# Differential attention: per-head probability combine and the hand-off of prompt and sample rows from the Vector engine to TensorE transposes and ScalarE copies

A Trainium2 kernel in raw Bass, reviewed for correctness before it was run.

## The reference

~~~python
import math
import jax
import jax.numpy as jnp
from jax import lax
import numpy as np
D_MODEL = 2048
BATCH = 1
SEQ = 256
DEPTH = 1
DEC_BATCH = 1
DEC_SEQ = 64
PAST_LEN = 512
CHUNK = 64
Q_BLOCK = 128
EPS = 1e-6
NEG_INF = -1e30
D_FF = 5632
DA_HEADS = 8
DA_HALF = 64
DA_HEAD_DIM = 2 * DA_HALF
DA_WIDTH = DA_HEADS * DA_HEAD_DIM
MLA_HEADS = 8
Q_LORA = 512
KV_LORA = 256
QK_NOPE = 128
QK_ROPE = 64
QK_HEAD = QK_NOPE + QK_ROPE
V_HEAD = 128
MLA_WIDTH = MLA_HEADS * V_HEAD
MIX_WIDTH = DA_WIDTH + MLA_WIDTH
IN_COLS = 3 * DA_WIDTH + Q_LORA + KV_LORA + QK_ROPE
ROPE_THETA = 10000.0
kernel_name = "hymba_diffattn_mla_macaron_stream"
def _rmsnorm(x, g):
    xf = x.astype(jnp.float32)
    y = xf * lax.rsqrt(jnp.mean(xf * xf, axis=-1, keepdims=True) + EPS)
    return (y * g.astype(jnp.float32)).astype(x.dtype)
def _swiglu(x, w_gate, w_up, w_down):
    return (jax.nn.silu(x @ w_gate) * (x @ w_up)) @ w_down
def _alibi_slopes(n):
    return jnp.asarray(np.array([2.0 ** (-8.0 * (i + 1) / n) for i in range(n)], np.float32))
def _rope(x, pos):
    half = x.shape[-1] // 2
    inv = ROPE_THETA ** (-jnp.arange(half, dtype=jnp.float32) / half)
    ang = pos.astype(jnp.float32)[:, None] * inv[None, :]
    cos = jnp.cos(ang)[:, None, :]
    sin = jnp.sin(ang)[:, None, :]
    xf = x.astype(jnp.float32)
    x1, x2 = xf[..., :half], xf[..., half:]
    return jnp.concatenate([x1 * cos - x2 * sin, x1 * sin + x2 * cos], axis=-1).astype(x.dtype)
def _chunk_mask(qpos, kpos):
    return (kpos[None, :] // CHUNK) <= (qpos[:, None] // CHUNK)
def _diff_attn_core(q, qpos, k, v, kpos, lam, slopes):
    mask = _chunk_mask(qpos, kpos)
    dist = jnp.abs(qpos[:, None] - kpos[None, :]).astype(jnp.float32)
    bias = -slopes[:, None, None] * dist[None]
    scale = DA_HALF ** -0.5
    def probs(qa, ka):
        s = jnp.einsum("bqhd,bkhd->bhqk", qa, ka, preferred_element_type=jnp.float32) * scale + bias
        return jax.nn.softmax(jnp.where(mask, s, NEG_INF), axis=-1)
    a = probs(q[..., :DA_HALF], k[..., :DA_HALF]) - lam * probs(q[..., DA_HALF:], k[..., DA_HALF:])
    return jnp.einsum("bhqk,bkhd->bqhd", a.astype(v.dtype), v)
def _mla_core(q, qpos, k, v, kpos):
    mask = _chunk_mask(qpos, kpos)
    s = jnp.einsum("bqhd,bkhd->bhqk", q, k, preferred_element_type=jnp.float32) * (QK_HEAD ** -0.5)
    p = jax.nn.softmax(jnp.where(mask, s, NEG_INF), axis=-1)
    return jnp.einsum("bhqk,bkhd->bqhd", p.astype(v.dtype), v)
def _attend(fn, q, qpos, blocked):
    if not blocked:
        return fn(q, qpos)
    B, T = q.shape[0], q.shape[1]
    nb = T // Q_BLOCK
    qb = jnp.moveaxis(q.reshape((B, nb, Q_BLOCK) + q.shape[2:]), 1, 0)
    pb = qpos.reshape(nb, Q_BLOCK)
    out = lax.map(lambda a: fn(a[0], a[1]), (qb, pb))
    return jnp.moveaxis(out, 0, 1).reshape((B, T) + out.shape[3:])
def _token_mix(h, qpos, past, w_in, lq1, lk1, lq2, lk2, da_subln, q_norm, w_uq,
               kv_norm, w_ukv, w_out, layer_idx, blocked):
    B, T, _ = h.shape
    z = h @ w_in
    o1, o2, o3 = DA_WIDTH, 2 * DA_WIDTH, 3 * DA_WIDTH
    o4, o5 = o3 + Q_LORA, o3 + Q_LORA + KV_LORA
    da_q = z[..., :o1].reshape(B, T, DA_HEADS, DA_HEAD_DIM)
    da_k = z[..., o1:o2].reshape(B, T, DA_HEADS, DA_HEAD_DIM)
    da_v = z[..., o2:o3].reshape(B, T, DA_HEADS, DA_HEAD_DIM)
    c_q = z[..., o3:o4]
    c_kv = _rmsnorm(z[..., o4:o5], kv_norm)
    k_r = _rope(z[..., o5:][:, :, None, :], qpos)[:, :, 0, :]
    q_m = (_rmsnorm(c_q, q_norm) @ w_uq).reshape(B, T, MLA_HEADS, QK_HEAD)
    q_m = jnp.concatenate([q_m[..., :QK_NOPE], _rope(q_m[..., QK_NOPE:], qpos)], axis=-1)
    if past is None:
        k_all, v_all, ckv_all, kr_all = da_k, da_v, c_kv, k_r
        kpos = qpos
    else:
        ck, cv, cckv, ckr = past
        k_all = jnp.concatenate([ck, da_k], axis=1)
        v_all = jnp.concatenate([cv, da_v], axis=1)
        ckv_all = jnp.concatenate([cckv, c_kv], axis=1)
        kr_all = jnp.concatenate([ckr, k_r], axis=1)
        kpos = jnp.arange(ck.shape[1] + T, dtype=jnp.int32)
    Tk = k_all.shape[1]
    lam_init = 0.8 - 0.6 * math.exp(-0.3 * layer_idx)
    lam = (jnp.exp(jnp.sum(lq1.astype(jnp.float32) * lk1.astype(jnp.float32)))
           - jnp.exp(jnp.sum(lq2.astype(jnp.float32) * lk2.astype(jnp.float32))) + lam_init)
    slopes = _alibi_slopes(DA_HEADS)
    out_da = _attend(lambda qb, pb: _diff_attn_core(qb, pb, k_all, v_all, kpos, lam, slopes),
                     da_q, qpos, blocked)
    out_da = _rmsnorm(out_da, da_subln) * (1.0 - lam_init)
    kv = (ckv_all @ w_ukv).reshape(B, Tk, MLA_HEADS, QK_NOPE + V_HEAD)
    k_m = jnp.concatenate(
        [kv[..., :QK_NOPE], jnp.broadcast_to(kr_all[:, :, None, :], (B, Tk, MLA_HEADS, QK_ROPE))], axis=-1)
    v_m = kv[..., QK_NOPE:]
    out_mla = _attend(lambda qb, pb: _mla_core(qb, pb, k_m, v_m, kpos), q_m, qpos, blocked)
    merged = jnp.concatenate([out_da.reshape(B, T, DA_WIDTH), out_mla.reshape(B, T, MLA_WIDTH)], axis=-1)
    return merged @ w_out, (da_k, da_v, c_kv, k_r)
def _trunk(x, qpos, caches, w, blocked):
    (ffn1_norm, ffn1_w_gate, ffn1_w_up, ffn1_w_down, mix_norm, w_in,
     lq1, lk1, lq2, lk2, da_subln, q_norm, w_uq, kv_norm, w_ukv, w_out,
     ffn2_norm, ffn2_w_gate, ffn2_w_up, ffn2_w_down, final_norm) = w
    states = []
    for l in range(DEPTH):
        x = x + 0.5 * _swiglu(_rmsnorm(x, ffn1_norm[l]), ffn1_w_gate[l], ffn1_w_up[l], ffn1_w_down[l])
        past = None if caches is None else (caches[0][l], caches[1][l], caches[2][l], caches[3][l])
        y, st = _token_mix(_rmsnorm(x, mix_norm[l]), qpos, past, w_in[l], lq1[l], lk1[l], lq2[l], lk2[l],
                           da_subln[l], q_norm[l], w_uq[l], kv_norm[l], w_ukv[l], w_out[l], l, blocked)
        x = x + y
        x = x + 0.5 * _swiglu(_rmsnorm(x, ffn2_norm[l]), ffn2_w_gate[l], ffn2_w_up[l], ffn2_w_down[l])
        states.append(st)
    y = _rmsnorm(x, final_norm)
    new_state = tuple(jnp.stack([s[i] for s in states], axis=0) for i in range(4))
    return y, new_state
def setup_inputs(seed: int = 0) -> dict:
    key = jax.random.key(seed)
    ks = jax.random.split(key, 32)
    f32 = jnp.float32
    L = DEPTH
    def nrm(k, shape, scale=1.0):
        return jax.random.normal(k, shape, f32) * scale
    def gain(k, n):
        return 1.0 + 0.05 * nrm(k, (L, n))
    return {
        "x_prompt": nrm(ks[0], (BATCH, SEQ, D_MODEL)),
        "x_sample": nrm(ks[1], (DEC_BATCH, DEC_SEQ, D_MODEL)),
        "cache_da_k": nrm(ks[2], (L, DEC_BATCH, PAST_LEN, DA_HEADS, DA_HEAD_DIM)),
        "cache_da_v": nrm(ks[3], (L, DEC_BATCH, PAST_LEN, DA_HEADS, DA_HEAD_DIM)),
        "cache_mla_ckv": nrm(ks[4], (L, DEC_BATCH, PAST_LEN, KV_LORA)),
        "cache_mla_krope": nrm(ks[5], (L, DEC_BATCH, PAST_LEN, QK_ROPE)),
        "ffn1_norm": gain(ks[6], D_MODEL),
        "ffn1_w_gate": nrm(ks[7], (L, D_MODEL, D_FF), D_MODEL ** -0.5),
        "ffn1_w_up": nrm(ks[8], (L, D_MODEL, D_FF), D_MODEL ** -0.5),
        "ffn1_w_down": nrm(ks[9], (L, D_FF, D_MODEL), D_FF ** -0.5),
        "mix_norm": gain(ks[10], D_MODEL),
        "w_in": nrm(ks[11], (L, D_MODEL, IN_COLS), D_MODEL ** -0.5),
        "da_lambda_q1": nrm(ks[12], (L, DA_HALF), 0.1),
        "da_lambda_k1": nrm(ks[13], (L, DA_HALF), 0.1),
        "da_lambda_q2": nrm(ks[14], (L, DA_HALF), 0.1),
        "da_lambda_k2": nrm(ks[15], (L, DA_HALF), 0.1),
        "da_subln": gain(ks[16], DA_HEAD_DIM),
        "mla_q_norm": gain(ks[17], Q_LORA),
        "mla_w_uq": nrm(ks[18], (L, Q_LORA, MLA_HEADS * QK_HEAD), Q_LORA ** -0.5),
        "mla_kv_norm": gain(ks[19], KV_LORA),
        "mla_w_ukv": nrm(ks[20], (L, KV_LORA, MLA_HEADS * (QK_NOPE + V_HEAD)), KV_LORA ** -0.5),
        "w_out": nrm(ks[21], (L, MIX_WIDTH, D_MODEL), MIX_WIDTH ** -0.5),
        "ffn2_norm": gain(ks[22], D_MODEL),
        "ffn2_w_gate": nrm(ks[23], (L, D_MODEL, D_FF), D_MODEL ** -0.5),
        "ffn2_w_up": nrm(ks[24], (L, D_MODEL, D_FF), D_MODEL ** -0.5),
        "ffn2_w_down": nrm(ks[25], (L, D_FF, D_MODEL), D_FF ** -0.5),
        "final_norm": 1.0 + 0.05 * nrm(ks[26], (D_MODEL,)),
    }
def reference(x_prompt, x_sample, cache_da_k, cache_da_v, cache_mla_ckv, cache_mla_krope,
              ffn1_norm, ffn1_w_gate, ffn1_w_up, ffn1_w_down, mix_norm, w_in,
              da_lambda_q1, da_lambda_k1, da_lambda_q2, da_lambda_k2, da_subln,
              mla_q_norm, mla_w_uq, mla_kv_norm, mla_w_ukv, w_out,
              ffn2_norm, ffn2_w_gate, ffn2_w_up, ffn2_w_down, final_norm):
    w = (ffn1_norm, ffn1_w_gate, ffn1_w_up, ffn1_w_down, mix_norm, w_in,
         da_lambda_q1, da_lambda_k1, da_lambda_q2, da_lambda_k2, da_subln,
         mla_q_norm, mla_w_uq, mla_kv_norm, mla_w_ukv, w_out,
         ffn2_norm, ffn2_w_gate, ffn2_w_up, ffn2_w_down, final_norm)
    pos_p = jnp.arange(x_prompt.shape[1], dtype=jnp.int32)
    y_prompt, st_p = _trunk(x_prompt, pos_p, None, w, True)
    past_len = cache_da_k.shape[2]
    pos_s = past_len + jnp.arange(x_sample.shape[1], dtype=jnp.int32)
    y_sample, st_s = _trunk(x_sample, pos_s,
                            (cache_da_k, cache_da_v, cache_mla_ckv, cache_mla_krope), w, False)
    new_da_k_p, new_da_v_p, new_ckv_p, new_kr_p = st_p
    new_da_k_s, new_da_v_s, new_ckv_s, new_kr_s = st_s
    return (y_prompt, y_sample, new_da_k_p, new_da_v_p, new_ckv_p, new_kr_p,
            new_da_k_s, new_da_v_s, new_ckv_s, new_kr_s)
_drawn_inputs = setup_inputs
def setup_inputs(seed=0):
    import zlib
    import numpy as np
    out = dict(_drawn_inputs(seed))
    spreads = {}
    factors = {'cache_mla_krope': 2.711, 'da_lambda_q2': 8.0, 'mla_q_norm': 8.0, 'ffn2_norm': 3.25}
    for name, (base, spread) in spreads.items():
        noise = np.random.default_rng([zlib.crc32(name.encode()), seed]).standard_normal(out[name].shape)
        drawn = base * np.exp(spread * noise) if base else spread * noise
        out[name] = jnp.asarray(drawn.astype(out[name].dtype))
    for name, factor in factors.items():
        out[name] = (out[name] * factor).astype(out[name].dtype)
    return out
~~~

## The kernel before

This version passed the check below.

Parts that the change does not touch are left out, as marked.

~~~python
from contextlib import ExitStack
import numpy as np
import concourse.bass as bass
from concourse import mybir
F32 = mybir.dt.float32
F32R = mybir.dt.float32r
ALU = mybir.AluOpType
ACT = mybir.ActivationFunctionType
AX_X = mybir.AxisListType.X
P = 128
D = 2048
KT = D // P
SEQ = 256
DEC = 64
T = SEQ + DEC
PAST = 512
CHUNK = 64
KEYS = PAST + DEC
F = 5632
UC = 512
UK = 4
PARTS = F // UC
HEADS = 8
DH = 128
HALF = 64
QL = 512
KVL = 256
ROPE = 64
QKH = DH + ROPE
ROPE_THETA = 10000.0
EPS = 1e-6
LAM_INIT = 0.2
JOB_CC, JOB_CTOK, JOB_KV = 20, 23, 26
DA_SCALE = HALF ** -0.5
MLA_SCALE = QKH ** -0.5
NEG = -1e30
BIG = 1e30
SLOPES = [2.0 ** (-8.0 * (i + 1) / HEADS) for i in range(HEADS)]
HB = 4
RAW_SLOTS = 4
SPLIT_SLOTS = 2
TOK = [(0, P), (P, P), (SEQ, DEC)]
NTOK = T + PAST
Y_JOBS = [(j, t, r0, rows) for j in range(4) for t, (r0, rows) in enumerate(TOK)]
C_ID, C_STACK, C_SWAP = 0, 128, 192
C_COS, C_SIN, C_DIST, C_DISTS, C_ALL = 320, 640, 960, 1344, 1920
G_F1, G_MIX, G_F2, G_FIN, G_SUB, G_Q, G_KV, G_ALL = 0, 16, 32, 48, 64, 65, 69, 71
FFN_UNITS, FFN_GROUPS = 12 * PARTS, 6 * PARTS
U_Z = FFN_UNITS
U_OA = U_Z + 32
U_UQ = U_OA + 4
U_OA2 = U_UQ + 3
U_UKV = (U_OA2 + 2, U_OA2 + 4)
U_OA3 = (U_OA2 + 3, U_OA2 + 5)
U_OB = U_OA2 + 6
U_F2 = U_OB + 8
U_END = U_F2 + FFN_UNITS
GR_Z = FFN_GROUPS
GR_OA = GR_Z + 8
GR_UQ = GR_OA + 2
GR_ROPE = GR_UQ + 3
GR_OA2 = GR_ROPE + 1
GR_OA3 = GR_OA2 + 1
GR_OB = GR_OA3 + 1
GR_F2 = GR_OB + 8
H_STEPS = PARTS - 1 + 4
Z_COLS = [0, 1024, 2048, 512, 1536, 2560, 3072, 3584]
Z_WIDTH = [UC] * 7 + [KVL + ROPE]
Z_TILE = [3, 0, 1, 2]
W_ALL = 15488
X_TOK, S_ROWS, S_LROWS = 0, 11904, 12032
F_GS, F_H, F_SQ, F_ACC, F_V, F_T = 6144, 7424, 8704, 9984, 11264, 11584
# ... lines 73 to 75 left out
M_QN, M_QR, M_KN, M_WUV, M_VM, M_KR, M_P, M_AT = 0, 2560, 3840, 5120, 7168, 10752, 11584, 12992
M_CQ, M_CKV, M_KRAW, M_SQ, M_V, M_Y, M_T, M_CTOK = 0, 3840, 4480, 4800, 6080, 6400, 6720, 11584
M_QABS, M_QRD = 14400, 14976
M_SQ2, M_CCT, M_CCKV, M_CKR, M_RT = 7168, 8704, 9728, 12608, 13120
M_WUKT, M_OLAT = M_P, M_AT + 768
M_CNEW, M_CTNEW = 8192, 8320
JOB_HB = 9
J_UKT, J_K, J_QABS, J_V = (0, 1), (2, 3, 5, 6), 4, (7, 8)
PW, DPW = 1344, 1408
PH = SEQ + P
SEGS = [(0, SEQ), (PH, SEQ), (SEQ, P), (PH + SEQ, P), (2 * PH, KEYS)]
KV_COLS = [(0, 0, KVL + ROPE), (KVL + ROPE, KVL, ROPE)]
Y_TOK = 0
Y_FIRST = 8
def build(nc, x_prompt, x_sample, cache_k, cache_v, cache_ckv, cache_kr,
# ... lines 91 to 96 left out
    with ctx:
        def sb(name, shape, dt):
            return ctx.enter_context(nc.sbuf_tensor(name, shape, dt))
        def sem(name):
            return ctx.enter_context(nc.semaphore(name))
# ... lines 102 to 114 left out
        lamin = sb("lamin", [HALF, 6], F32)
        lam = sb("lam", [P, 10], F32)
        tok = sb("tok", [P, 12], F32)
        xs = sb("xs", [P, 12], F32)
        stat = sb("stat", [P, 2, 20], F32)
        ps = ctx.enter_context(nc.psum_tensor("ps", [P, 8, 512], F32))
        ident = tab[:, C_ID:C_ID + P]
        id_in = sem("id_in")
        tab_in = sem("tab_in")
# ... lines 124 to 143 left out
        x_turned = sem("x_turned")
        x_copied = sem("x_copied")
        x_hi = sem("x_hi")
        x_lo = sem("x_lo")
        x_sums = sem("x_sums")
        x_mean = sem("x_mean")
        x_root = sem("x_root")
        x_spread = sem("x_spread")
        x_rstd = sem("x_rstd")
        mov_hi_done = sem("mov_hi_done")
        mov_lo_done = sem("mov_lo_done")
        squared = sem("squared")
        sq_added = sem("sq_added")
        norm_folded = sem("norm_folded")
        sum_ready = sem("sum_ready")
        mean_ready = sem("mean_ready")
        root_ready = sem("root_ready")
        rstd_ready = sem("rstd_ready")
        silu_done = sem("silu_done")
        gate_scaled = sem("gate_scaled")
        up_tile = sem("up_tile")
        h_tile = sem("h_tile")
        h_hi_done = sem("h_hi_done")
        h_lo_done = sem("h_lo_done")
        job_ready = sem("job_ready")
        job_drained = sem("job_drained")
        qd_zero = sem("qd_zero")
        qd_set = sem("qd_set")
        scores_ready = sem("scores_ready")
        biased = sem("biased")
        max_ready = sem("max_ready")
        exp_done = sem("exp_done")
        rows_ready = sem("rows_ready")
        at_ready = sem("at_ready")
        at_copied = sem("at_copied")
        fill_ready = sem("fill_ready")
        fill_drained = sem("fill_drained")
        pad_zero = sem("pad_zero")
        olat_ready = sem("olat_ready")
        olat_copied = sem("olat_copied")
        o_ready = sem("o_ready")
        o_split = sem("o_split")
        o_copied = sem("o_copied")
        o_hi_done = sem("o_hi_done")
        o_lo_done = sem("o_lo_done")
        lam_sq = sem("lam_sq")
        lam_sum = sem("lam_sum")
        lam_exp = sem("lam_exp")
        lam_ready = sem("lam_ready")
        n_sq = sem("n_sq")
        n_folded = sem("n_folded")
        n_sum = sem("n_sum")
        n_mean = sem("n_mean")
        n_root = sem("n_root")
        n_out = sem("n_out")
        n_hi = sem("n_hi")
        n_lo = sem("n_lo")
        swap_ready = sem("swap_ready")
        roped = sem("roped")
        c_ready = sem("c_ready")
        k_stored = sem("k_stored")
        v_stored = sem("v_stored")
        ctok_stored = sem("ctok_stored")
        y_stored = sem("y_stored")
        down_tile = sem("down_tile")
        y_tile = sem("y_tile")
        sq_tile = sem("sq_tile")
# ... lines 211 to 284 left out
        def score_seg(at, width, b=0):
            if at >= 768:
                return ps[:, b + 2:b + 4, :].rearrange("p a b -> p (a b)")[:, at - 768:at - 768 + width]
            return ps[:, b + at // PH, at % PH:at % PH + width]
        def block_of(w, r0, c0, width=UC):
            return w[0, bass.ds(r0, UK * P), bass.ds(c0, width)].rearrange("(k p) c -> p k c", p=P)
# ... lines 291 to 389 left out
        def _(pool):
# ... lines 391 to 398 left out
            def add_squares(e):
                for q in range(1, 4):
# ... lines 401 to 403 left out
                    pool.tensor_tensor(wk(F_ACC, 4 * T), wk(F_ACC, 4 * T), wk(F_SQ, 4 * T),
                                       ALU.add).then_inc(sq_added, 1)
            def scale_gate(f, i):
                pool.wait_ge(silu_done, PARTS * f + 1 + i)
                pool.tensor_tensor(wk3(F_GS, 4, T), wk3(F_GS, 4, T), R4, ALU.mult).then_inc(gate_scaled, 1)
            def store_tokens(at, width, col, dst_prompt, dst_sample, stored):
                for t, (r0, rows) in enumerate(TOK):
                    dst = (dst_prompt[r0:r0 + rows, col:col + width] if t < 2
# ... lines 412 to 450 left out
        def _(act):
# ... lines 452 to 462 left out
            def next_hi(s, i=0):
                if s + 1 < U_END:
                    hi(s + 1, i, KV_COLS if U_Z + 28 <= s + 1 < U_Z + 32 else None)
            def moving_hi(e, q, col):
                for j in range(4 * q, 4 * q + 4):
                    last = act.activation(mov_hi[:, j, :], xT[:, j, :], ACT.Copy, scale=gains[:, col + j:col + j + 1])
# ... lines 469 to 628 left out
            def z_steps(z):
                for j in range(4):
# ... lines 631 to 636 left out
                    if z == 1 and j == 2:
                        act.wait_ge(lam_sum, 1)
                        act.activation(lam[:, 0:2], ps[:, 0, 0:2], ACT.Exp).then_inc(lam_exp, 1)
                    if z in (2, 5):
                        job_steps(z // 3, j)
# ... lines 642 to 646 left out
            def exps(c, src, p, scale):
                act.wait_ge(max_ready, c + 1)
                st = stat[:, c % 2, :]
                for k, (a, w) in enumerate(SEGS):
                    last = act.activation(wk(p + a, w), src(a, w), ACT.Exp, bias=st[:, 5 + k:6 + k],
                                          scale=scale, accum_out=st[:, 10 + k:11 + k])
                last.then_inc(exp_done, 1)
            def norm_root(k, v, y, n):
                act.wait_ge(n_mean, k)
                act.activation(wk(y, n), wk(v, n), ACT.Sqrt).then_inc(n_root, 1)
            def da_exps(h):
                p = p_at(h)
                exps(h, lambda a, w: wk(p + a, w), p, 1.0)
            def job_steps(hf, j):
                if j == 1:
                    for t, (r0, rows) in enumerate(TOK):
                        n = 10 * hf + t
                        drain_job(n, wk(D_KTOK + UC * t, UC, slice(0, rows)), ps[0:rows, job_bank(n), :])
                if j == 2:
                    for hh in range(HB):
                        n = 10 * hf + 3 + hh
                        drain_job(n, wk(D_CKT + PAST * hh, PAST), ps[:, job_bank(n), :])
                    act.wait_ge(qd_zero, hf + 1)
                    act.wait_ge(drained, GR_Z + 3 * hf + 1)
                    for half in range(2):
                        d = slice(HALF * half, HALF * half + HALF)
                        last = act.copy(wk3(D_QD, 4, P, d)[:, :, DEC * half:DEC * half + DEC],
                                        wk3(D_QT, 4, T, d)[:, :, SEQ:T])
                    last.then_inc(qd_set, 1)
                if j == 3:
                    da_exps(HB * hf)
            for hf in range(2):
                for z in range(3 * hf, 3 * hf + 3):
                    z_steps(z)
                if hf == 1:
                    act.wait_ge(v_stored, 16 * 3)
                for t, (r0, rows) in enumerate(TOK):
                    n = 10 * hf + 7 + t
                    drain_job(n, wk(D_VTOK + UC * t, UC), ps[:, job_bank(n), :])
                def da_copy(h):
                    act.wait_ge(at_ready, h + 1)
                    b = 4 * hf
                    act.copy(wk(D_AT, 384), ps[:, b, 0:384])
                    act.copy(wk(D_AT + 384, 512), ps[:, b + 1, :])
                    act.copy(wk(D_AT + 896, P), ps[:, b, 384:512]).then_inc(at_copied, 1)
                h0 = HB * hf
                da_copy(h0)
                da_exps(h0 + 1)
                da_exps(h0 + 2)
                da_copy(h0 + 1)
                da_exps(h0 + 3)
                da_copy(h0 + 2)
                next_hi(U_Z + 4 * (3 * hf + 3))
                da_copy(h0 + 3)
                act.wait_ge(o_copied, h0 + HB)
                act.activation(wk(D_KT, 4 * T), wk(D_QT, 4 * T), ACT.Square).then_inc(n_sq, 1)
            def o_hi(hf, at):
                act.wait_ge(n_out, hf + 1)
                act.wait_ge(unit_used, U_Z + 28 + hf + 1)
                act.copy(mov_hi[:, 4 * hf:4 * hf + 4, :].rearrange("p a b -> p (a b)"),
                         wk(at, 4 * T)).then_inc(o_hi_done, 1)
            def latent_steps(j):
                if j == 1:
                    o_hi(0, D_O0)
                if j == 2:
                    act.wait_ge(drained, GR_Z + 7)
                    act.activation(wk(M_SQ, 4 * T), wk(M_CQ, 4 * T), ACT.Square).then_inc(n_sq, 1)
                    o_hi(1, D_O1)
                if j == 3:
                    drain_job(JOB_CC, wk(M_KR + T, PAST), ps[:, job_bank(JOB_CC), :])
                    norm_root(3, M_V, M_Y, T)
            z_steps(6)
            z_steps(7)
            next_hi(U_OA)
            act.wait_ge(drained, GR_Z + 8)
            act.activation(wk(M_SQ2, 2 * T), wk(M_CKV, 2 * T), ACT.Square).then_inc(n_sq, 1)
            next_hi(U_OA + 1)
# ... lines 724 to 748 left out
            def mla_exps(c):
                act.wait_ge(at_ready, c)
                exps(c, lambda a, w: score_seg(a, w, pair_half((c - HEADS) // 2)), M_P, MLA_SCALE)
            def mla_copy(c):
                act.wait_ge(at_ready, c + 1)
                b = turned_half(c)
                act.copy(wk3(M_AT, 2, 384), ps[:, b:b + 2, 0:384])
# ... lines 756 to 817 left out
        def _(dve):
# ... lines 819 to 834 left out
            def next_lo(s, i=0):
                if s + 1 < U_END:
                    lo(s + 1, i, KV_COLS if U_Z + 28 <= s + 1 < U_Z + 32 else None)
            def moving_lo(e, q, col):
                dve.wait_ge(mov_hi_done, 4 * (e - 1) + q + 1)
                for j in range(4 * q, 4 * q + 4):
                    last = dve.scalar_tensor_tensor(mov_lo[:, j, :], xT[:, j, :], gains[:, col + j:col + j + 1],
                                                    mov_hi[:, j, :].bitcast(F32), ALU.mult, ALU.subtract)
                last.then_inc(mov_lo_done, 1)
# ... lines 844 to 848 left out
            def norm_mean(e, bank):
                dve.wait_ge(sq_added, 3 * (e - 1) + 3)
                link(dve.tensor_tensor(wk(F_ACC, 2 * T), wk(F_ACC, 2 * T), wk(F_ACC + 2 * T, 2 * T), ALU.add))
                dve.tensor_tensor(wk(F_ACC, T), wk(F_ACC, T), wk(F_ACC + T, T), ALU.add).then_inc(norm_folded, 1)
                dve.wait_ge(sum_ready, e)
                dve.tensor_scalar(wk(F_V, T), ps[:, bank, 0:T], 1.0 / D, EPS, ALU.mult, ALU.add).then_inc(mean_ready, 1)
            def norm_rest(e):
                dve.wait_ge(root_ready, e)
                link(dve.reciprocal(wk(F_T, T), wk(F_T, T)))
                y, a = newton(F_V, F_T, F_SQ, T)
                dve.scalar_tensor_tensor(rstd[:, :], a, 1.5, y, ALU.add, ALU.mult).then_inc(rstd_ready, 1)
                dve.wait_ge(rstd_ready, e)
            def ffn(f, u0, g0):
# ... lines 862 to 877 left out
                def drain_down(s, i, g, q):
                    dve.wait_ge(unit_used, s + 1 + 12 * i)
                    dve.scalar_tensor_tensor(xT[:, 4 * q:4 * q + 4, :], bank4(g), 0.5, xT[:, 4 * q:4 * q + 4, :],
                                             ALU.mult, ALU.add).then_inc(drained, 1)
                for j in range(8):
                    if f == 0 and j == 0:
# ... lines 884 to 970 left out
            def tail_steps(s, g):
                def drain_last(m):
# ... lines 973 to 976 left out
                    dve.scalar_tensor_tensor(xT[:, 12 + m, :], bank4(g)[:, m, :], 0.5, xT[:, 12 + m, :],
                                             ALU.mult, ALU.add).then_inc(y_tile, 1)
                drain_last(0)
                drain_last(1)
# ... lines 981 to 1009 left out
            def x_norm():
                dve.wait_ge(x_sums, 3)
                dve.tensor_scalar(xs[:, 0:3], xs[:, 0:3], 1.0 / D, EPS, ALU.mult, ALU.add).then_inc(x_mean, 1)
                dve.wait_ge(x_root, 1)
                y, a, v = xs[:, 3:6], xs[:, 6:9], xs[:, 0:3]
                link(dve.reciprocal(y, y))
                link(dve.tensor_tensor(a, y, y, ALU.mult))
                link(dve.tensor_tensor(a, a, v, ALU.mult))
                link(dve.tensor_scalar(a, a, -0.5, 1.5, ALU.mult, ALU.add))
                link(dve.tensor_tensor(a, a, y, ALU.mult))
                dve.wait_ge(ones_set, 1)
# ... lines 1021 to 1069 left out
            def inverse_sums(c):
                dve.wait_ge(exp_done, c + 1)
                st = stat[:, c % 2, :]
                link(dve.reciprocal(st[:, 15:20], st[:, 10:15]))
                return st
            def maxes(c, prompt, sample, scale):
                st = stat[:, c % 2, :]
                dve.tensor_reduce(st[:, 0:2], prompt[:, :, 0:SEQ], AX_X, ALU.max)
                dve.tensor_reduce(st[:, 2:4], prompt[:, :, SEQ:PH], AX_X, ALU.max)
                link(dve.tensor_reduce(st[:, 4:5], sample, AX_X, ALU.max))
                dve.tensor_scalar(st[:, 5:10], st[:, 0:5], -scale, None, ALU.mult).then_inc(max_ready, 1)
            def bias_and_max(h):
                if h == 0:
# ... lines 1083 to 1086 left out
                if h >= 2:
                    dve.wait_ge(at_ready, h - 2 if h % HB == HB - 1 else h - 1)
                if h % HB != 2:
                    dve.memset(wk(p + PW, P - DEC), 0.0)
                dve.scalar_tensor_tensor(wk3(p, 2, PH), over(tab[:, C_DIST:C_DIST + PH], 2), -SLOPES[h],
                                         ps[:, b:b + 2, 0:PH], ALU.mult, ALU.add)
                dve.scalar_tensor_tensor(wk(p + 768, PAST), tab[:, C_DISTS:C_DISTS + PAST], -SLOPES[h],
                                         ps[:, b + 2, :], ALU.mult, ALU.add)
                dve.scalar_tensor_tensor(wk(p + 768 + PAST, DEC), tab[:, C_DISTS + PAST:C_DISTS + KEYS], -SLOPES[h],
                                         ps[:, b, PH:PH + DEC], ALU.mult, ALU.add).then_inc(biased, 1)
                dve.wait_ge(biased, h + 1)
                st = stat[:, h % 2, :]
                pairs = wk3(p, 2, PH)
                dve.tensor_reduce(st[:, 5:7], pairs[:, :, 0:SEQ], AX_X, ALU.max, negate=True)
                dve.tensor_reduce(st[:, 7:9], pairs[:, :, SEQ:PH], AX_X, ALU.max, negate=True)
                dve.tensor_reduce(st[:, 9:10], wk(p + 2 * PH, KEYS), AX_X, ALU.max, negate=True).then_inc(max_ready, 1)
            def da_norm(hf, j):
                if j == 1:
                    dve.wait_ge(n_sum, hf + 1)
                    dve.tensor_scalar(wk3(D_CKT, 4, T), ps[:, 4 * hf:4 * hf + 4, 0:T], 1.0 / DH, EPS, ALU.mult,
                                      ALU.add).then_inc(n_mean, 1)
                if j in (2, 3):
                    dve.wait_ge(n_root, hf + 1)
                    y = wk(D_CV + 2 * T * (j - 2), 2 * T)
                    link(dve.reciprocal(y, y))
                if j == 4:
                    newton(D_CKT, D_CV, D_KT, 4 * T)
                if j == 5:
                    y, a = wk(D_CV, 4 * T), wk(D_KT, 4 * T)
                    link(dve.scalar_tensor_tensor(y, a, 1.5, y, ALU.add, ALU.mult))
                    dve.scalar_tensor_tensor(wk(D_O1 if hf else D_O0, 4 * T), wk(D_QT, 4 * T),
                                             gains[:, G_SUB:G_SUB + 1], y, ALU.mult, ALU.mult).then_inc(n_out, 1)
            for hf in range(2):
                z_steps(3 * hf)
                if hf == 0:
                    z_drain(0, D_QT)
                    dve.tensor_tensor(lamin[:, 4:6], lamin[:, 0:2], lamin[:, 2:4], ALU.mult).then_inc(lam_sq, 1)
                    dve.tensor_scalar(gains[:, G_SUB:G_SUB + 1], gains[:, G_SUB:G_SUB + 1], 1.0 - LAM_INIT, None,
                                      ALU.mult)
                    link(dve.memset(lam[:, 5:10], 1.0))
                z_steps(3 * hf + 1, D_QT)
                z_drain(3 * hf + 1, D_KT)
                if hf == 0:
                    dve.wait_ge(lam_exp, 1)
                    link(dve.scalar_tensor_tensor(lam[:, 6:7], lam[:, 1:2], LAM_INIT, lam[:, 0:1],
                                                  ALU.subtract, ALU.subtract))
                    dve.tensor_copy(lam[:, 8:9], lam[:, 6:7])
                    link(dve.tensor_copy(lam[64:128, 9:10], lam[64:128, 6:7]))
                z_steps(3 * hf + 2)
                z_drain(3 * hf + 2, D_VT)
                def da_combine(h):
                    st = inverse_sums(h)
                    p = p_at(h)
                    rows = ((0, SEQ, 15), (SEQ, P, 17))
                    for at, w, k in rows:
                        ins = dve.tensor_scalar(wk(p + PH + at, w), wk(p + PH + at, w), st[:, k + 1:k + 2],
                                                lam[:, k - 9:k - 8], ALU.mult, ALU.mult)
                    link(ins)
                    for at, w, k in rows:
                        dve.scalar_tensor_tensor(wk(p + at, w), wk(p + at, w), st[:, k:k + 1],
                                                 wk(p + PH + at, w), ALU.mult, ALU.add)
                    dve.tensor_scalar(wk(p + 768, KEYS), wk(p + 768, KEYS), st[:, 19:20], lam[:, 9:10],
                                      ALU.mult, ALU.mult).then_inc(rows_ready, 1)
                def copy_o(h):
                    dve.wait_ge(o_ready, h + 1)
                    at, o = D_QT + T * (h % HB), ps[:, 4 * hf + 2 + h % 2, :]
                    dve.tensor_copy(wk(at + SEQ, DEC), o[:, SEQ:SEQ + DEC]).then_inc(o_split, 1)
                    dve.tensor_copy(wk(at, SEQ), o[:, 0:SEQ])
                    dve.wait_ge(o_split, h + 1)
                    dve.tensor_tensor(wk(at + SEQ, DEC), wk(at + SEQ, DEC), o[:, SEQ + DEC:SEQ + 2 * DEC],
                                      ALU.add).then_inc(o_copied, 1)
                h0 = HB * hf
                da_combine(h0)
                bias_and_max(h0 + 1)
                bias_and_max(h0 + 2)
                da_combine(h0 + 1)
                bias_and_max(h0 + 3)
                da_combine(h0 + 2)
                copy_o(h0)
                da_combine(h0 + 3)
                copy_o(h0 + 1)
                next_lo(U_Z + 4 * (3 * hf + 3))
                copy_o(h0 + 2)
                copy_o(h0 + 3)
            def o_lo(hf, at):
                dve.wait_ge(o_hi_done, hf + 1)
                sl = slice(4 * hf, 4 * hf + 4)
                dve.tensor_tensor(mov_lo[:, sl, :].rearrange("p a b -> p (a b)"), wk(at, 4 * T),
                                  mov_hi[:, sl, :].rearrange("p a b -> p (a b)").bitcast(F32),
                                  ALU.subtract).then_inc(o_lo_done, 1)
            def latent_fold(k, at, tiles):
                dve.wait_ge(n_sq, k)
                if tiles == 4:
                    link(dve.tensor_tensor(wk(at, 2 * T), wk(at, 2 * T), wk(at + 2 * T, 2 * T), ALU.add))
                dve.tensor_tensor(wk(at, T), wk(at, T), wk(at + T, T), ALU.add).then_inc(n_folded, 1)
            def latent_mean(k, bank, tiles):
                dve.wait_ge(n_sum, k)
                dve.tensor_scalar(wk(M_V, T), ps[:, bank, 0:T], 1.0 / (P * tiles), EPS, ALU.mult,
                                  ALU.add).then_inc(n_mean, 1)
            def latent_root(k):
                dve.wait_ge(n_root, k)
                link(dve.reciprocal(wk(M_Y, T), wk(M_Y, T)))
                y, a = newton(M_V, M_Y, M_T, T)
                link(dve.scalar_tensor_tensor(y, a, 1.5, y, ALU.add, ALU.mult))
            def latent_scale(at, tiles, col):
                y = wk(M_Y, T)
                for j in range(tiles):
                    last = dve.scalar_tensor_tensor(wk(at + T * j, T), wk(at + T * j, T),
                                                    gains[:, col + j:col + j + 1], y, ALU.mult, ALU.mult)
                last.then_inc(n_out, 1)
            def latent_steps(j):
# ... lines 1198 to 1202 left out
            def drain_out(s, g, c):
                dve.wait_ge(unit_used, s + 1)
                dve.tensor_tensor(xT[:, 4 * c:4 * c + 4, :], bank4(g), xT[:, 4 * c:4 * c + 4, :],
                                  ALU.add).then_inc(drained, 1)
            z_steps(6)
            z_steps(7, M_CQ)
# ... lines 1209 to 1216 left out
            link(dve.tensor_tensor(wk(M_RT + T, T), ps[:, 6, 0:T], sin, ALU.mult))
            dve.tensor_tensor(wk(M_KR, T), wk(M_RT, T), wk(M_RT + T, T), ALU.add).then_inc(roped, 1)
            latent_mean(4, 7, 2)
            next_lo(U_OA + 1)
# ... lines 1221 to 1240 left out
            dve.wait_ge(drained, GR_ROPE + 1)
            link(dve.tensor_tensor(wk(M_QR, 4 * T), wk(M_QR, 4 * T), wk(M_RT, 4 * T), ALU.add))
            for half in range(2):
                d = slice(ROPE * half, ROPE * half + ROPE)
# ... lines 1245 to 1253 left out
            def mask_and_max(c):
                dve.wait_ge(scores_ready, c + 1)
                b = pair_half((c - HEADS) // 2)
                for end in (SEQ, PH):
                    hidden = ps[0:64, b:b + 2, end - 64:end]
                    ins = dve.tensor_scalar(hidden, hidden, NEG, None, ALU.add)
                link(ins)
                maxes(c, ps[:, b:b + 2, 0:PH], score_seg(2 * PH, KEYS, b), MLA_SCALE)
            def mla_scale(c):
                st = inverse_sums(c)
                dve.wait_ge(at_ready, c)
                for k, (a, w) in enumerate(SEGS):
                    ins = dve.tensor_scalar(wk(M_P + a, w), wk(M_P + a, w), st[:, 15 + k:16 + k], None, ALU.mult)
                ins.then_inc(rows_ready, 1)
            def drain_fill(k):
                dve.wait_ge(fill_ready, k + 1)
                x = xT[:, 12 + k % 4, :]
                dve.tensor_tensor(x, ps[:, fill_bank(k), 0:T], x, ALU.add).then_inc(
                    fill_drained if k < 7 else drained, 1)
            def mla_o_lo(c):
# ... lines 1274 to 1300 left out
            dve.wait_ge(tok_sum, 1)
            dve.tensor_scalar(tok[:, 0:3], ps[:, 3, 0:3 * P:P], 1.0 / D, EPS, ALU.mult, ALU.add).then_inc(tok_mean, 1)
            dve.wait_ge(tok_mean, 1)
            dve.wait_ge(tok_root, 1)
# ... lines 1305 to 1307 left out
            link(dve.scalar_tensor_tensor(a, a, -0.5, v, ALU.mult, ALU.mult))
            dve.scalar_tensor_tensor(a, a, 1.5, y, ALU.add, ALU.mult).then_inc(tok_rstd, 1)
            dve.wait_ge(tok_rstd, 1)
            for n, (j, t, r0, rows) in enumerate(Y_JOBS):
# ... lines 1312 to 1316 left out
        def _(pe):
# ... lines 1318 to 1406 left out
            def turn_tile(j, t):
                r0 = TOK[t][0]
                return pe.transpose(ps[:, x_bank(j), r0:r0 + P], wk(X_TOK + t * D + P * j, P), ident)
            pe.wait_ge(ones_set, 1)
            for _ in range(12):
# ... lines 1412 to 1437 left out
            def z_unit(z, q):
# ... lines 1439 to 1465 left out
                if z == 7 and q == 2:
                    pe.wait_ge(drained, GR_Z + 7)
                    pe.wait_ge(cc_in, 16 * 3)
                    for kt in range(4):
                        ins = pe.transpose(ps[:, job_bank(JOB_CC), P * kt:P * kt + P], wk(M_CKR + P * kt, P), ident)
                    ins.then_inc(job_ready, 1)
            def z_group(z, q0=0):
# ... lines 1473 to 1477 left out
            for hf in range(2):
                z_group(3 * hf, 1 if hf else 0)
                z_group(3 * hf + 1)
                def turn_tokens(n0, at):
                    for t, (r0, rows) in enumerate(TOK):
# ... lines 1483 to 1485 left out
                        for hh in range(HB):
                            ins = pe.transpose(ps[0:rows, job_bank(n0 + t), P * hh:P * hh + P],
                                               wk(at + T * hh + r0, rows), ident)
                        ins.then_inc(job_ready, 1)
                def turn_cache(hh):
                    n = 10 * hf + 3 + hh
                    if hh:
                        pe.wait_ge(job_drained, n - 3)
                    for kt in range(4):
                        ins = pe.transpose(ps[:, job_bank(n), P * kt:P * kt + P], wk(D_CST + UC * kt + P * hh, P), ident)
                    ins.then_inc(job_ready, 1)
                def da_scores(h):
                    if h > HB * hf:
                        pe.wait_ge(biased, h)
                    hh, b = h % HB, scores_half(hf)
                    qd = wk(D_QD + P * hh, P)
                    pe.matmul(ps[:, b + 2, :], qd, wk(D_CKT + PAST * hh, PAST), start=True, stop=True)
                    pe.matmul(ps[:, b, PH:PH + DEC], qd, wk(D_KT + T * hh + SEQ, DEC), start=True, stop=True)
                    for at, rows, keys in ((0, slice(P, SEQ), SEQ), (SEQ, slice(0, P), P)):
                        for half in range(2):
                            d = slice(HALF * half, HALF * half + HALF)
                            q, k = wk(D_QT + T * hh, T, d), wk(D_KT + T * hh, T, d)
                            ins = pe.matmul(ps[:, b + half, at:at + keys], q[:, rows], k[:, 0:keys],
                                            start=True, stop=True)
                    ins.then_inc(scores_ready, 1)
                z_unit(3 * hf + 2, 0)
                pe.wait_ge(drained, GR_Z + 3 * hf + 2)
                turn_tokens(10 * hf, D_KT)
                z_unit(3 * hf + 2, 1)
                pe.wait_ge(ck_in, 16 * (hf + 1))
                for hh in range(HB):
                    turn_cache(hh)
                z_unit(3 * hf + 2, 2)
                pe.wait_ge(job_drained, 10 * hf + 7)
                pe.wait_ge(qd_set, hf + 1)
                da_scores(HB * hf)
                z_unit(3 * hf + 2, 3)
                def da_transpose(h):
                    pe.wait_ge(rows_ready, h + 1)
                    p = p_at(h)
                    for col, at in ((0, SEQ), (P, 0), (SEQ, P)):
                        pe.transpose(ps[:, 4 * hf, col:col + P], wk(p + at, P), ident)
                    for kt in range(4):
                        pe.transpose(ps[:, 4 * hf + 1, P * kt:P * kt + P], wk(p + 768 + P * kt, P), ident)
                    pe.transpose(ps[:, 4 * hf, 384:512], wk(p + 768 + PAST, P), ident).then_inc(at_ready, 1)
                def da_values(h):
                    pe.wait_ge(at_copied, h + 1)
                    if h == HB * hf:
                        pe.wait_ge(job_drained, 10 * hf + 10)
                        pe.wait_ge(cv_in, 16 * (hf + 1))
                    if h >= 2:
                        pe.wait_ge(o_copied, h - 1)
                    out = ps[:, 4 * hf + 2 + h % 2, :]
                    hd = P * (h % HB)
                    pe.matmul(out[:, 0:SEQ], wk(D_VTOK + hd, P), wk(D_AT, SEQ), start=True, stop=False)
                    pe.matmul(out[:, P:SEQ], wk(D_VTOK + UC + hd, P), wk(D_AT + SEQ, P), start=False, stop=True)
                    for kt in range(4):
                        pe.matmul(out[:, SEQ:SEQ + P], wk(D_CV + UC * kt + hd, P), wk(D_AT + 384 + P * kt, P),
                                  start=(kt == 0), stop=False)
                    pe.matmul(out[:, SEQ:SEQ + P], wk(D_VTOK + 2 * UC + hd, P), wk(D_AT + 896, P),
                              start=False, stop=True).then_inc(o_ready, 1)
                h0 = HB * hf
                da_scores(h0 + 1)
                pe.wait_ge(drained, GR_Z + 3 * hf + 3)
                turn_tokens(10 * hf + 7, D_VT)
                da_transpose(h0)
                z_tile(3 * hf + 3, 0, 0, 2)
                da_scores(h0 + 2)
                da_values(h0)
                da_scores(h0 + 3)
                z_tile(3 * hf + 3, 0, 2, 5)
                da_transpose(h0 + 1)
                z_tile(3 * hf + 3, 0, 5, 8)
                da_values(h0 + 1)
                z_tile(3 * hf + 3, 0, 8, 10)
# ... lines 1561 to 1579 left out
            for a in range(2):
                for kt in range(4):
                    ins = pe.transpose(ps[:, job_bank(JOB_CC + 1 + a), P * kt:P * kt + P],
                                       wk(M_CCKV + KVL * kt + P * a, P), ident)
                ins.then_inc(job_ready, 1)
            out_unit(U_OA + 1, GR_OA, 1, first=False)
# ... lines 1586 to 1591 left out
            for t, (r0, rows) in enumerate(TOK):
                b = job_bank(JOB_CTOK + t)
                for a in range(2):
                    pe.transpose(ps[0:rows, b, P * a:P * a + P], wk(M_CKV + T * a + r0, rows), ident)
                pe.matmul(ps[0:rows, b, KVL:KVL + ROPE], wk(M_KR + r0, rows), tab[:, C_ID:C_ID + ROPE],
                          start=True, stop=True).then_inc(job_ready, 1)
# ... lines 1598 to 1644 left out
            def mla_transpose(c):
                pe.wait_ge(rows_ready, c + 1)
                b = turned_half(c)
                for half in range(2):
                    for col, at in ((0, PH * half + SEQ), (P, PH * half), (SEQ, PH * half + P)):
                        pe.transpose(ps[:, b + half, col:col + P], wk(M_P + at, P), ident)
                for kt in range(4):
                    pe.transpose(ps[:, b + 2, P * kt:P * kt + P], wk(M_P + 768 + P * kt, P), ident)
                pe.transpose(ps[:, b, 384:512], wk(M_P + 768 + PAST, P), ident).then_inc(at_ready, 1)
            def mla_values(c):
                pe.wait_ge(at_copied, c + 1)
# ... lines 1656 to 1820 left out
_INS = ["x_prompt", "x_sample", "cache_da_k", "cache_da_v", "cache_mla_ckv", "cache_mla_krope",
# ... lines 1822 to 1825 left out
_OUTS = [(1, SEQ, D), (1, DEC, D),
         (1, 1, SEQ, HEADS, DH), (1, 1, SEQ, HEADS, DH), (1, 1, SEQ, KVL), (1, 1, SEQ, ROPE),
         (1, 1, DEC, HEADS, DH), (1, 1, DEC, HEADS, DH), (1, 1, DEC, KVL), (1, 1, DEC, ROPE)]
def kernel(**inputs):
# ... lines 1830 to 1834 left out
    args = [nc.dram_tensor(name, a.shape, F32, kind="ExternalInput").ap() for name, a in arrays.items()]
    args += [nc.dram_tensor(f"out_{i}", shape, F32, kind="ExternalOutput").ap() for i, shape in enumerate(_OUTS)]
# ... lines 1837 to 1840 left out
~~~

## The change

The change shortens the per-head chain between softmax and value matmuls. `da_combine` folds lambda into the inverse sums once, finishes the prompt rows first and announces them on `prompt_ready`, so TensorE can transpose them while the Vector engine still scales the sample rows. TensorE then signals `prompt_turned`, and ScalarE copies the three prompt tiles out of PSUM while the sample tiles are being transposed. `rows_ready`, `at_ready` and `at_copied` keep their old meaning for the whole head.

~~~diff
--- before.py
+++ after.py
@@ -173,8 +173,10 @@
         biased = sem("biased")
         max_ready = sem("max_ready")
         exp_done = sem("exp_done")
         rows_ready = sem("rows_ready")
+        prompt_ready = sem("prompt_ready")
+        prompt_turned = sem("prompt_turned")
         at_ready = sem("at_ready")
         at_copied = sem("at_copied")
         fill_ready = sem("fill_ready")
         fill_drained = sem("fill_drained")
@@ -683,11 +685,12 @@
                 for t, (r0, rows) in enumerate(TOK):
                     n = 10 * hf + 7 + t
                     drain_job(n, wk(D_VTOK + UC * t, UC), ps[:, job_bank(n), :])
                 def da_copy(h):
-                    act.wait_ge(at_ready, h + 1)
+                    act.wait_ge(prompt_turned, h + 1)
                     b = 4 * hf
                     act.copy(wk(D_AT, 384), ps[:, b, 0:384])
+                    act.wait_ge(at_ready, h + 1)
                     act.copy(wk(D_AT + 384, 512), ps[:, b + 1, :])
                     act.copy(wk(D_AT + 896, P), ps[:, b, 384:512]).then_inc(at_copied, 1)
                 h0 = HB * hf
                 da_copy(h0)
@@ -1135,19 +1138,20 @@
                 z_steps(3 * hf + 2)
                 z_drain(3 * hf + 2, D_VT)
                 def da_combine(h):
                     st = inverse_sums(h)
+                    link(dve.tensor_tensor(st[:, 15:20], st[:, 15:20], lam[:, 5:10], ALU.mult))
                     p = p_at(h)
                     rows = ((0, SEQ, 15), (SEQ, P, 17))
                     for at, w, k in rows:
-                        ins = dve.tensor_scalar(wk(p + PH + at, w), wk(p + PH + at, w), st[:, k + 1:k + 2],
-                                                lam[:, k - 9:k - 8], ALU.mult, ALU.mult)
+                        ins = dve.tensor_scalar(wk(p + at, w), wk(p + at, w), st[:, k:k + 1], None, ALU.mult)
                     link(ins)
                     for at, w, k in rows:
-                        dve.scalar_tensor_tensor(wk(p + at, w), wk(p + at, w), st[:, k:k + 1],
-                                                 wk(p + PH + at, w), ALU.mult, ALU.add)
-                    dve.tensor_scalar(wk(p + 768, KEYS), wk(p + 768, KEYS), st[:, 19:20], lam[:, 9:10],
-                                      ALU.mult, ALU.mult).then_inc(rows_ready, 1)
+                        ins = dve.scalar_tensor_tensor(wk(p + at, w), wk(p + PH + at, w), st[:, k + 1:k + 2],
+                                                       wk(p + at, w), ALU.mult, ALU.add)
+                    ins.then_inc(prompt_ready, 1)
+                    dve.tensor_scalar(wk(p + 768, KEYS), wk(p + 768, KEYS), st[:, 19:20], None,
+                                      ALU.mult).then_inc(rows_ready, 1)
                 def copy_o(h):
                     dve.wait_ge(o_ready, h + 1)
                     at, o = D_QT + T * (h % HB), ps[:, 4 * hf + 2 + h % 2, :]
                     dve.tensor_copy(wk(at + SEQ, DEC), o[:, SEQ:SEQ + DEC]).then_inc(o_split, 1)
@@ -1520,12 +1524,14 @@
                 pe.wait_ge(qd_set, hf + 1)
                 da_scores(HB * hf)
                 z_unit(3 * hf + 2, 3)
                 def da_transpose(h):
-                    pe.wait_ge(rows_ready, h + 1)
+                    pe.wait_ge(prompt_ready, h + 1)
                     p = p_at(h)
                     for col, at in ((0, SEQ), (P, 0), (SEQ, P)):
-                        pe.transpose(ps[:, 4 * hf, col:col + P], wk(p + at, P), ident)
+                        ins = pe.transpose(ps[:, 4 * hf, col:col + P], wk(p + at, P), ident)
+                    ins.then_inc(prompt_turned, 1)
+                    pe.wait_ge(rows_ready, h + 1)
                     for kt in range(4):
                         pe.transpose(ps[:, 4 * hf + 1, P * kt:P * kt + P], wk(p + 768 + P * kt, P), ident)
                     pe.transpose(ps[:, 4 * hf, 384:512], wk(p + 768 + PAST, P), ident).then_inc(at_ready, 1)
                 def da_values(h):
~~~

## The check

The check is the build for the chip, then a run in the instruction-level simulator with its race detector on. The run must end, and the outputs must be finite and agree with the reference within bounds. The ways it can end:

A. it passes
B. a data race: two accesses to the same memory (SBUF, PSUM or DRAM) that nothing orders, a PSUM bank conflict among them
C. a semaphore race: a wait that different increments can meet, or an increment or clear that is not ordered with a wait and can change what the wait sees
D. deadlock or hang: instructions wait on each other for ever, whether the build finds the cycle, the simulator stops, or the run times out
E. NaN or inf turns up in an output or on the way
F. wrong values: finite, but they differ from the reference by more than the check allows
G. a read of memory that was never written or still holds another tile's data, or an access out of bounds
H. the build refuses the kernel: no space, an operand or instruction that the hardware rules do not allow, or a check of the builder such as low-precision accumulation
I. the chip stops the program with an error

## The review, before the run

**PSUM bank `4 * hf` (least trust).** `da_transpose(h)` writes columns 0:384 of bank `4 * hf` and increments `prompt_turned`. It then waits for `rows_ready`, writes four tiles into bank `4 * hf + 1`, and finally writes `ps[:, 4 * hf, 384:512]`, which is bank `4 * hf` again.

ScalarE's `da_copy(h)` now runs `act.copy(wk(D_AT, 384), ps[:, b, 0:384])` with `b = 4 * hf` after `prompt_turned` only. Before the change this copy sat behind `at_ready`, so every TensorE write to the bank was finished.

The question is what now orders that read against the last transpose. TensorE's only wait after `prompt_turned` is `rows_ready`, which the Vector engine raises at the end of `da_combine`. Nothing in `da_combine` after `prompt_ready` waits on ScalarE. ScalarE's `at_ready` wait comes after the first copy. No path exists in either direction.

The columns are disjoint (0:384 against 384:512), but the bank and all four partition quadrants are the same. The Trainium skill's "PSUM — Partial Sum Buffer" page says a TensorE write and a ScalarE access to one bank and quadrant collide even at different columns, and must be guarded by bank.

Timing offers only luck. At `h0` ScalarE may be waiting, and the copy costs about (172 + 384) / 1.2 ≈ 460 ns while TensorE first does four tiles in the next bank. At `h0 + 1` ScalarE still has `da_exps(h0 + 2)` in front of `da_copy`, five activations over 1344 elements. The copy can then slide onto the last transpose. A detector that works from ordering reports the pair at the first head.

**Bank `4 * hf + 1`.** It is read only after `at_ready`. Safe.

**Next head's overwrite of both banks.** `da_values(h)` waits `at_copied >= h + 1` and precedes `da_transpose(h + 1)` on TensorE in the visible order. Safe.

**`D_AT` reuse.** The early copy for `h + 1` overwrites columns that `da_values(h)` reads. `prompt_turned` for `h + 1` is raised by a TensorE instruction after those matmuls, and TensorE completes in order. Safe.

**Probability rows.** The prompt transposes read `p + 0 .. p + 384`. Both `scalar_tensor_tensor` writes end before `prompt_ready`, which sits on the later one. The concurrent sample scaling touches `p + 768 .. p + 1344`, and TensorE reads it after `rows_ready`. Reuse of the slot in `bias_and_max` still waits `at_ready`, raised by the last transpose. Safe.

**Vector chain.** The reciprocal is linked, the new `tensor_tensor` on `st[:, 15:20]` is linked, and the two scalings are linked before the adds. `lam[:, 5:10]` is fully written by the linked memset and the later linked updates. Safe.

**`stat` reuse.** Head `h + 2` writes columns 5:15 of the same half. `da_combine` reads columns 10:15 only in the reciprocal, and `exps(h + 2)` needs a `max_ready` that the Vector engine raises after `da_combine(h)`. Safe.

**Numerics.** `lam[:, 5]` and `lam[:, 7]` are 1; columns 6 and 8 hold minus lambda. Column 9 is 1 on partitions 0–63 and minus lambda on 64–127. So `st[:, 16]` and `st[:, 18]` become minus lambda over the sum, and the new result is P1/s1 − lambda·P2/s2 as before. Only rounding changes.

**Counts.** `prompt_ready` and `prompt_turned` each rise once per head, eight in all, and are awaited as `h + 1`. `rows_ready` and `at_ready` still rise once per head, so the MLA counts from 8 on hold. Each semaphore has one producer engine. There is no cycle: TensorE waits on the Vector engine, and `da_combine` waits on other engines only through `exp_done`.

**Operands.** The `tensor_scalar` form with a `[P, 1]` scalar and `None` already appears in `mla_scale`. Shapes match.

A 14%, B 78%, C 2%, D 1%, E 1%, F 2%, G 1%, H 1%, I 0%.

Forecast: B

## The result

The version failed with a data race.

~~~text
PsumBankConflict: PSUM bank conflict (core 0): Activation READ(ps) and the earlier PE WRITE(ps) both use PSUM bank 0, partitions 0-31, and nothing orders them: the earlier instruction is PE instruction #7046 and engine Activation is only synchronized with PE instructions through #7041. Two engines may not access one 2048-byte PSUM bank within the same 32-partition quadrant at the same time, reads included and whether or not their bytes overlap (here partitions 0-127 on PE and 0-127 on Activation): the bank is one single-ported RAM per partition and the hardware does not arbitrate. On trn2 the NEFF runs to completion and NRT reports TRAINIUM_NC_ERROR_TYPE_PSUM_COLLISION (NRT_EXEC_COMPLETED_WITH_ERR, code 1004), a colliding read can return corrupted data and a colliding Activation or DVE write is mostly dropped; measured for every pairing of a PE write, an Activation read or write and a DVE read or write in one block, clean across quadrants and across banks. Order the two with a semaphore wait, or put them on different banks. (neuron-cc's scheduler fences such pairs, in a pass concourse does not run; Tile serializes the accesses to each PSUM bank.)
Prior Instruction I-4551 :  PE Matmult out=[dt.float32@ps_set+384:[[4096, 128], [1, 128]]] in=[dt.float32@tab_set:[[1920, 128], [1, 128]], dt.float32@work_set+9472:[[15488, 128], [1, 128]]] start_tensor_calc=True stop_tensor_calc=True is_transpose=True tile_size=(128, 128) tile_position=(0, 0)  update:S[at_ready]++1
Current Instruction I-829 : ACT TensorCopy wait:S[prompt_turned]>=1 out=[dt.float32@work_set+11008:[[15488, 128], [1, 384]]] in=[dt.float32@ps_set:[[4096, 128], [1, 384]]] 
  Fil
~~~

## The repair

A later version passed the same check. Against the failing version:

~~~diff
--- before.py
+++ after.py
@@ -169,19 +169,18 @@
         job_drained = sem("job_drained")
         qd_zero = sem("qd_zero")
         qd_set = sem("qd_set")
         scores_ready = sem("scores_ready")
         biased = sem("biased")
         max_ready = sem("max_ready")
         exp_done = sem("exp_done")
         rows_ready = sem("rows_ready")
         prompt_ready = sem("prompt_ready")
-        prompt_turned = sem("prompt_turned")
         at_ready = sem("at_ready")
         at_copied = sem("at_copied")
         fill_ready = sem("fill_ready")
         fill_drained = sem("fill_drained")
         pad_zero = sem("pad_zero")
         olat_ready = sem("olat_ready")
         olat_copied = sem("olat_copied")
         o_ready = sem("o_ready")
         o_split = sem("o_split")
@@ -680,22 +679,21 @@
             for hf in range(2):
                 for z in range(3 * hf, 3 * hf + 3):
                     z_steps(z)
                 if hf == 1:
                     act.wait_ge(v_stored, 16 * 3)
                 for t, (r0, rows) in enumerate(TOK):
                     n = 10 * hf + 7 + t
                     drain_job(n, wk(D_VTOK + UC * t, UC), ps[:, job_bank(n), :])
                 def da_copy(h):
-                    act.wait_ge(prompt_turned, h + 1)
+                    act.wait_ge(at_ready, h + 1)
                     b = 4 * hf
                     act.copy(wk(D_AT, 384), ps[:, b, 0:384])
-                    act.wait_ge(at_ready, h + 1)
                     act.copy(wk(D_AT + 384, 512), ps[:, b + 1, :])
                     act.copy(wk(D_AT + 896, P), ps[:, b, 384:512]).then_inc(at_copied, 1)
                 h0 = HB * hf
                 da_copy(h0)
                 da_exps(h0 + 1)
                 da_exps(h0 + 2)
                 da_copy(h0 + 1)
                 da_exps(h0 + 3)
                 da_copy(h0 + 2)
@@ -1522,20 +1520,19 @@
                 z_unit(3 * hf + 2, 2)
                 pe.wait_ge(job_drained, 10 * hf + 7)
                 pe.wait_ge(qd_set, hf + 1)
                 da_scores(HB * hf)
                 z_unit(3 * hf + 2, 3)
                 def da_transpose(h):
                     pe.wait_ge(prompt_ready, h + 1)
                     p = p_at(h)
                     for col, at in ((0, SEQ), (P, 0), (SEQ, P)):
-                        ins = pe.transpose(ps[:, 4 * hf, col:col + P], wk(p + at, P), ident)
-                    ins.then_inc(prompt_turned, 1)
+                        pe.transpose(ps[:, 4 * hf, col:col + P], wk(p + at, P), ident)
                     pe.wait_ge(rows_ready, h + 1)
                     for kt in range(4):
                         pe.transpose(ps[:, 4 * hf + 1, P * kt:P * kt + P], wk(p + 768 + P * kt, P), ident)
                     pe.transpose(ps[:, 4 * hf, 384:512], wk(p + 768 + PAST, P), ident).then_inc(at_ready, 1)
                 def da_values(h):
                     pe.wait_ge(at_copied, h + 1)
                     if h == HB * hf:
                         pe.wait_ge(job_drained, 10 * hf + 10)
                         pe.wait_ge(cv_in, 16 * (hf + 1))
~~~

## Which parts matter

Each of these was run through the same check:

- only the part of the repair at lines 689 to 692 (from `act.wait_ge(prompt_turned, h + 1)`) of the failing version: passed the check
- only the part of the repair at lines 1531 to 1532 (from `ins = pe.transpose(ps[:, 4 * hf, col:col + P], wk(p + at, P), ident)`) of the failing version: deadlocked ("DeadlockException: Deadlock detected! / simulate(): machine quiescent with 24 timeline(s) still parked — deadlock: /   core 0 I-1790: parked on SemWait { wait: SyncWait { sync_type: semaphore, id: 163, ant_name: Some("exp_done"), wait_mode: sem_ge_imm, wait_value: Some(2), wait_reg: None }, receive_overhead_ns: 7 }")

## Why

**The fault.** Two engines use one PSUM bank, and nothing orders them. `da_transpose(h)` writes bank `4 * hf` in two places. The first loop writes columns 0:384 and raises `prompt_turned` with `ins.then_inc(prompt_turned, 1)`. After the `rows_ready` wait and four tiles into bank `4 * hf + 1`, the last tile goes back to the first bank: `pe.transpose(ps[:, 4 * hf, 384:512], ...)`, which raises `at_ready`.

On ScalarE, `da_copy(h)` waits only for `prompt_turned` before `act.copy(wk(D_AT, 384), ps[:, b, 0:384])`, with `b = 4 * hf`. Its `at_ready` wait comes after that copy. TensorE does not wait for ScalarE between the two transposes: its only wait there is on `rows_ready`, which the Vector engine raises. So neither the copy nor the last transpose is ordered before the other.

**The message.** The wait `S[prompt_turned]>=1` gives `h + 1 = 1`, so this is head 0, `hf` is 0 and the bank is 0. The read is 384 columns of bank 0. The write is 128 columns at `ps_set+384`, and it carries `at_ready`.

ScalarE is synchronized with TensorE through #7041, and the write is #7046. The gap of five fits the five transposes after `prompt_turned`: four for bank 1 and the last for bank 0. Columns 0:384 and 384:512 do not overlap, but the rule is per bank and quadrant, and both accesses cover partitions 0-127.

The tool names the transpose as the earlier of the two, so in this run the copy came behind it. The report is about missing order. It does not show that the two overlapped in time.

**The repair.** The lines in `da_copy` remove the fault: `act.wait_ge(at_ready, h + 1)` now stands before all three copies. `at_ready` sits on the last transpose of the head, so every write that `da_transpose(h)` makes to both banks is complete before ScalarE reads. The next head's writes were already held back, because `da_values(h)` waits for `at_copied` and, where the order is printed, stands between the two `da_transpose` calls. This restores the order itself, so it is a cure and not a silencing. That part alone passed the check.

The TensorE lines that drop the `prompt_turned` increment are only tidying. Run alone they deadlocked, because nothing raises `prompt_turned` any more. ScalarE reaches `da_copy(h0)` first and parks on that wait. Its `da_exps(h0 + 1)`, which stands after it, would raise `exp_done` to 2. The Vector engine's `da_combine(h0 + 1)` needs that value, and the printed parked wait for 2 fits this. TensorE's `da_values(h0)` needs `at_copied` from the same blocked copy. Removing the semaphore's declaration is tidying too, and was not run by itself.

`prompt_ready`, the reordered `da_combine` and the folded lambda all stay in the passing version. The hand-off from the Vector engine to TensorE was sound. The repair gives up only the overlap of ScalarE's first copy with the sample transposes.

**Not settled.** Keeping all of that overlap would need the last sample tile in a bank that ScalarE is not reading. Bank `4 * hf + 1` is full with four tiles of 128 columns. Making the last transpose wait for a semaphore raised by the first copy would also order the pair and keep part of the overlap. Neither was run. The evidence also does not show how often the two accesses would meet in time.

## On a chip

It can do harm. The Trainium skill's "PSUM — Partial Sum Buffer" page reports that a TensorE write and a ScalarE read in one bank and quadrant raise `PSUM_COLLISION` even at disjoint columns, and that colliding reads mostly return wrong data. Whether this pair meets in time on a chip is not shown, so the harm depends on timing.

## The review in hindsight

The review named the cause and the right letter. The step that decided it was to list every write to bank `4 * hf` and see that the last one comes after the new signal: "finally writes `ps[:, 4 * hf, 384:512]`, which is bank `4 * hf` again". It then looked for an edge in both directions, closed both, and did not let the disjoint columns excuse the pair. It also foresaw a report at the first head, and the wait value 1 in the message confirms that.

Its timing aside is weaker. It supposed that at `h0` "ScalarE may be waiting" and placed the likelier meeting at `h0 + 1`. The tool lists the transpose as the earlier access at head 0, so ScalarE was not ahead there. The forecast did not rest on this.

Of the places it closed as safe, `prompt_ready`, the use of `stat` and the lambda factors are kept in the version that passed. The early copy into `D_AT` is not kept, so that version does not test what the review said of it.

## What to carry to other kernels

When one "all done" semaphore is split into an early and a late signal, list every write the producer still makes after the early one, and compare banks and quadrants with what the early consumer reads. Disjoint columns of a PSUM bank do not separate two engines; only order, another bank or another quadrant does. When a split signal is withdrawn, change its waiter together with its increment: removing the increment alone deadlocked here, while moving the waiter alone passed.
